# A change to a kernel

A Trainium2 kernel in Tile for eight cores. Each change is traced through the code before it is run; then its result is given, and at the end why.

## The inputs

From the reference program:

~~~python
D_MODEL = 1024
BATCH = 1
SEQ = 512
DEPTH = 2
GRID_W = 64
Q_BLOCK = 128
HEAD_DIM = 64
EPS = 1e-6
A_HEADS = 8
A_KV_HEADS = 2
A_GROUP = A_HEADS // A_KV_HEADS
A_WIDTH = A_HEADS * HEAD_DIM
A_KV_WIDTH = A_KV_HEADS * HEAD_DIM
ROPE_THETA = 10000.0
B_WIDTH = D_MODEL // 2
B_GROUPS = 8
CONV_WIDTH = 31
EVEN_IN = A_WIDTH + 2 * A_KV_WIDTH + 2 * B_WIDTH
EVEN_MIX = A_WIDTH + B_WIDTH
C_HEADS = 8
C_HEAD_DIM = D_MODEL // (2 * C_HEADS)
C_WIDTH = 2 * C_HEADS * C_HEAD_DIM
ODD_IN = 3 * C_WIDTH
REL_BUCKETS = 32
REL_MAX_DIST = 128
MOE_GROUPS = 4
MOE_PER_GROUP = 8
MOE_EXPERTS = MOE_GROUPS * MOE_PER_GROUP
MOE_TOPK = 2
MOE_HIDDEN = 512
MOE_BLOCK = 128
N_EVEN = (DEPTH + 1) // 2
N_ODD = DEPTH // 2
kernel_name = 'hybrid_gqa_conformer_diffattn_hmoe_encoder'
~~~

The reference program's inputs, by name, type and shape, before any split over the cores:

~~~text
x: bfloat16 [1, 512, 1024]
norm_mix: bfloat16 [2, 1024]
norm_ffn: bfloat16 [2, 1024]
norm_final: bfloat16 [1024]
ev_w_in: bfloat16 [1, 1024, 1792]
ev_q_norm: bfloat16 [1, 64]
ev_k_norm: bfloat16 [1, 64]
ev_conv_w: bfloat16 [1, 31, 512]
ev_conv_b: bfloat16 [1, 512]
ev_gn_g: bfloat16 [1, 512]
ev_gn_b: bfloat16 [1, 512]
ev_w_out: bfloat16 [1, 1024, 1024]
od_w_in: bfloat16 [1, 1024, 3072]
od_lam_q1: bfloat16 [1, 64]
od_lam_k1: bfloat16 [1, 64]
od_lam_q2: bfloat16 [1, 64]
od_lam_k2: bfloat16 [1, 64]
od_subln: bfloat16 [1, 128]
od_w_out: bfloat16 [1, 1024, 1024]
rel_bias: bfloat16 [32, 8]
moe_w_group: bfloat16 [2, 1024, 4]
moe_b_group: bfloat16 [2, 4]
moe_w_expert: bfloat16 [2, 1024, 32]
moe_b_expert: bfloat16 [2, 32]
moe_w1: bfloat16 [2, 32, 1024, 512]
moe_w3: bfloat16 [2, 32, 1024, 512]
moe_w2: bfloat16 [2, 32, 512, 1024]
~~~

## The kernel

This version passes the check below. Parts that the changes do not touch are left out, as marked.

~~~python
import math
import numpy as np
import concourse.bass as bass
from concourse import mybir
F32 = mybir.dt.float32
BF = mybir.dt.bfloat16
I32 = mybir.dt.int32
ALU = mybir.AluOpType
ACT = mybir.ActivationFunctionType
AX = mybir.AxisListType
ET = mybir.EngineType
GROUPS = [list(range(8))]
# ... lines 13 to 65 left out
def kernel(tc, ins, outs):
    import ml_dtypes
    nc = tc.nc
    ins = {k: v[tuple(slice(None) for _ in v.shape)] for k, v in ins.items()}
    pin = [False]
# ... lines 71 to 83 left out
    V, S, T, P, D = (Ordered(e) for e in (nc.vector, nc.scalar, nc.tensor, nc.gpsimd, nc.sync))
# ... lines 85 to 94 left out
    with contextlib.ExitStack() as es:
        cpool = es.enter_context(tc.tile_pool(name="consts", bufs=1))
        wpool = es.enter_context(tc.tile_pool(name="weights", bufs=1))
        sp = es.enter_context(tc.tile_pool(name="work", bufs=1))
        sm = es.enter_context(tc.tile_pool(name="small", bufs=1))
        s2p = es.enter_context(tc.tile_pool(name="mid", bufs=2))
        psp = es.enter_context(tc.psum_pool(name="ps", bufs=8))
        def ps(dt=F32):
            return psp.tile([128, 512 if dt == F32 else 1024], dt, tag="ps", name="ps")
        pin[0] = True
        rowa = cpool.tile([8, 128], BF, name="rowa")
        P.dma_start(out=rowa[:], in_=ins["norm_mix"][0:1].rearrange("l (k p) -> (l k) p", p=128))
        rowq = sp.tile([1, 128], BF, name="rowq")
        P.dma_start(out=rowq[:, 0:64], in_=ins["ev_q_norm"])
        P.dma_start(out=rowq[:, 64:128], in_=ins["ev_k_norm"])
        cB = cpool.tile([128, 896], BF, name="cB")
        D.dma_start(out=cB[:], in_=cb_d[:, :])
# ... lines 112 to 116 left out
        D.dma_start(out=wz[:, :, 0:64], in_=win[:, :, bass.ds(pid_sp * 64, 64)])
        D.dma_start(out=wz[:, :, 64:128], in_=win[:, :, bass.ds(kvh * 64 + 512, 64)])
# ... lines 119 to 121 left out
        D.dma_start(out=wz[:, :, 128:192], in_=win[:, :, bass.ds(kvh * 64 + 640, 64)])
        rope = sp.tile([128, 2, 4, 64], F32, tag="f1", name="rope")
        D.dma_start(out=rope[:].rearrange("p a c d -> p (a c d)"), in_=rope_d[:, :])
        cF = cpool.tile([128, 536], F32, name="cF")
        D.dma_start(out=cF[:], in_=cf_d[:, :])
        D.dma_start(out=wz[:, :, 192:256], in_=win[:, :, bass.ds(pid_sp * 64 + 768, 64)])
        D.dma_start(out=wz[:, :, 256:320], in_=win[:, :, bass.ds(pid_sp * 64 + 1280, 64)])
        rows = cpool.tile([36, 128], BF, name="rows")
        V.memset(rows[:], 0.0)
        cw2 = cpool.tile([16, 128], BF, name="cw2")
# ... lines 132 to 137 left out
        wrb = sp.tile([128, 2, 8, 36], BF, tag="xb", name="wrb")
        P.dma_start(out=cw2[0:16, 0:64], in_=ins["ev_conv_w"][0, 0:31:2, :])
        P.dma_start(out=cw2[0:15, 64:128], in_=ins["ev_conv_w"][0, 1:31:2, :])
        P.dma_start(out=rows[33:34, 64:128], in_=ins["ev_gn_g"])
        P.dma_start(out=rows[34:35, 64:128], in_=ins["ev_gn_b"])
        P.dma_start(out=rows[35:36, 64:128], in_=ins["ev_conv_b"])
        D.dma_start(out=rows[0:16, :], in_=ins["norm_mix"].rearrange("l (k p) -> (l k) p", p=128))
        D.dma_start(out=rows[16:32, :], in_=ins["norm_ffn"].rearrange("l (k p) -> (l k) p", p=128))
        D.dma_start(out=rows[32:33, :], in_=ins["od_subln"])
        pin[0] = False
        def after(inst, *deps):
            for d in deps:
                tc.add_manual_dep(inst.ins, d.ins.name,
# ... lines 151 to 153 left out
        def load(which, gate=()):
            for f in which:
                inst = f()
                after(inst, *gate)
                if len(chain) >= 2:
                    after(inst, chain[-2])
                chain.append(inst)
# ... lines 161 to 164 left out
        def moe_loads(l, tiles):
            res = []
            for t, n in zip(tiles, ("moe_w1", "moe_w3", "moe_w2")):
                res.append([
                    (lambda t=t, n=n, g=g: D.dma_start(
                        out=t[:, g],
                        in_=ins[n][l, bass.ds(pid_sp + g * 8, 1)].rearrange("o (k p) n -> p (o k) n", p=128)))
                    for g in range(4)])
            return res
        wout = wpool.tile([128, 8, 1024], BF, tag="wout", name="wout")
        wo = ins["ev_w_out"][0].rearrange("(s r p) n -> s p r n", s=2, p=64)
        moe_w = moe_tiles()
        l1_, l3_, l2_ = moe_loads(0, moe_w)
        pin[0] = True
        load([lambda s=s: D.dma_start(out=wout[s * 64:(s + 1) * 64, :, :], in_=wo[s]) for s in range(2)])
        xown = sp.tile([128, 512], BF, name="xown")
        for dh in range(2):
            D.dma_start(out=xown[dh * 64:(dh + 1) * 64, :],
                        in_=x[0, bass.ds(pid_sp * 64, 64), dh * 512:(dh + 1) * 512])
        rb2 = rowp[:, 0:72].rearrange("o (l n) -> o l n", l=2)
        D.dma_start(out=rb2[:, :, 0:4], in_=ins["moe_b_group"].unsqueeze(0))
        D.dma_start(out=rb2[:, :, 4:36], in_=ins["moe_b_expert"].unsqueeze(0))
        load([l1_[0]])
        for l in range(2):
            D.dma_start(out=wrb[:, l, :, 0:4], in_=ins["moe_w_group"][l].rearrange("(k p) n -> p k n", p=128))
            D.dma_start(out=wrb[:, l, :, 4:36], in_=ins["moe_w_expert"][l].rearrange("(k p) n -> p k n", p=128))
        load([l3_[0]])
        D.dma_start(out=ohs[:], in_=oh_d[:, :])
        D.dma_start(out=rbc[:], in_=ins["rel_bias"])
        for i, n in enumerate(("od_lam_q1", "od_lam_k1", "od_lam_q2", "od_lam_k2")):
            D.dma_start(out=lamv[:, i, :], in_=ins[n])
        D.dma_start(out=rown[:], in_=ins["norm_final"].unsqueeze(0))
        load([l1_[1], l3_[1], l1_[2], l3_[2]])
        pin[0] = False
        identB = cB[:, 0:128]
        identF = cF[:, 0:128]
        flip = [0]
        def evac(out, in_, scale=None):
            flip[0] ^= 1
            if flip[0]:
                if scale is None:
                    V.tensor_copy(out, in_)
                else:
                    V.tensor_scalar(out, in_, scale, None, ALU.mult)
            else:
                if scale is None:
                    S.copy(out, in_)
                else:
                    S.activation(out, in_, ACT.Copy, scale=scale)
        def rsq(ap):
            n = ap.free_size()
            mh = cF[:, 528:528 + n]
            if len(ap.shape) == 3:
                mh = mh.rearrange("p (a b) -> p a b", a=ap.shape[1])
            P.tensor_tensor(ap, ap, mh, ALU.pow)
        def rstd_of(xt):
            junk = sm.tile([128, 512], BF, name="junk")
            ss = sm.tile([128, 1], F32, name="ss")
            S.activation(junk[:], xt, ACT.Square, accum_out=ss[:])
            pq = ps()
            T.matmul(pq[:, 0:1], lhsT=cF[:, 128:256], rhs=ss[:], start=True, stop=True)
            r = sm.tile([128, 1], F32, name="rstd")
            V.tensor_scalar(r[:], pq[:, 0:1], 1e-6, None, ALU.add)
            rsq(r[:])
            return r
        def normalise(pn, pes, smes, ch):
# ... lines 231 to 242 stand in the diff
                n = cc.remote_dma_broadcast_einops(dst, src, remote_sem=r, **kw)
                cc.wait_inc(r, 16, acquire=[dst])
        def warm(n):
            pw = ps()
            was, pin[0] = pin[0], True
# ... lines 248 to 270 stand in the diff
            S.copy(xT[:, :, :, 1, :], pxv)
            msg = sp.tile([128, 512], BF, tag="msg", name="msg")
            V.tensor_scalar(msg[:], x1[:], r[:], None, ALU.mult)
            plg = ps()
            for c in range(4):
                for dh in range(2):
                    T.matmul(plg[:, 0:36], lhsT=xT[:, c, dh].rearrange("p q t -> p (q t)"),
                             rhs=wr[:, l, dh * 4 + c, :], start=(c + dh == 0), stop=(c + dh == 4))
            lg = sm.tile([128, 36], F32, name="lg")
            V.scalar_tensor_tensor(lg[:], plg[:, 0:36], r[:], gbc[:, l * 36:l * 36 + 36], ALU.mult, ALU.add)
            gm = sm.tile([128, 1], F32, name="gm")
            V.reduce_max(gm[:], lg[:, 0:4], axis=AX.X)
# ... lines 283 to 285 left out
            V.scalar_tensor_tensor(em[:].rearrange("p (g i) -> p g i", g=4),
                                   oh[:].unsqueeze(2).to_broadcast([128, 4, 8]), 1e30,
                                   lg[:, 4:36].rearrange("p (g i) -> p g i", g=4), ALU.mult, ALU.add)
            m8 = sm.tile([128, 8], F32, name="m8")
            V.max(m8[:], em[:])
            nm = sm.tile([128, 2], F32, name="nm")
            V.tensor_scalar(nm[:, 0:1], m8[:, 0:1], -1.0, None, ALU.mult)
            V.tensor_scalar(nm[:, 1:2], gm[:], -1.0, None, ALU.mult)
            ee = sm.tile([128, 32], F32, name="ee")
            S.activation(ee[:], em[:], ACT.Exp, bias=nm[:, 0:1])
            ge = sm.tile([128, 4], F32, name="ge")
            gs = sm.tile([128, 1], F32, name="gs")
            S.activation(ge[:], lg[:, 0:4], ACT.Exp, bias=nm[:, 1:2], accum_out=gs[:])
            ex = sm.tile([128, 32], F32, name="ex")
            den = sm.tile([128, 1], F32, name="den")
            V.scalar_tensor_tensor(ex[:], em[:], m8[:, 1:2], ee[:], ALU.is_ge, ALU.mult, accum_out=den[:])
# ... lines 302 to 304 left out
            V.reciprocal(rd[:], dg[:])
            gmsg = sm.tile([128, 32], BF, name="gmsg")
            V.tensor_scalar(gmsg[:], ex[:], rd[:], None, ALU.mult)
            ev = sp.tile([128, 8, 512], BF, tag="bigB", name="ev")
            gev = sm.tile([128, 8, 32], BF, name="gev")
            with tc.collective(replica_groups=GROUPS, shared_outs=[ev[:], gev[:]], sems=2) as cc:
                ra, rb = cc.sems
                cc.remote_dma_broadcast_einops(ev[:], msg[:], remote_sem=ra, repeat="R p f -> S p R f")
# ... lines 313 to 318 stand in the diff
            hk = V.tensor_copy(gl[:], gev[:].rearrange("p r (g i) -> p r g i", g=4)[:, :, :, bass.ds(pid_v, 1)]
                          .rearrange("p r g o -> p r (g o)"))
            hook(hk)
            M = sm.tile([128, 9, 4], BF, name="M")
            V.memset(M[:, 8, :], 0.0)
            V.tensor_scalar(M[:, 0:8, :], gl[:], 0.0, None, ALU.is_gt)
            gt = sm.tile([128, 8], BF, name="gt")
            with nc.allow_low_precision(reason="one nonzero term"):
                V.reduce_sum(gt[:], gl[:], axis=AX.X)
            pp = ps()
            pv = pp[:, 0:36].rearrange("p (r e) -> p r e", e=4)
            T.matmul(pv, lhsT=cB[0:64, 512:640], rhs=M[0:64], start=True, stop=False)
            for R in range(8):
                T.matmul(pv[:, R + 1:9, :], lhsT=cB[0:64, 640:768],
                         rhs=M[0:64, R, :].unsqueeze(1).to_broadcast([64, 8 - R, 4]),
                         start=False, stop=(R == 7))
# ... lines 335 to 339 left out
            V.tensor_tensor(t2[:], rk[:, 0:8, :], cF[:, 256:288].rearrange("p (r e) -> p r e", e=4), ALU.add)
            t3 = sm.tile([128, 8, 4], F32, name="t3")
            V.tensor_tensor(t3[:], t1[:], t2[:], ALU.mult)
            slot = sm.tile([128, 8], F32, name="slot")
            V.reduce_sum(slot[:], t3[:], axis=AX.X)
            oneh = sp.tile([128, 8, 256], BF, tag="oneh", name="oneh")
            for R in range(8):
                V.tensor_scalar(oneh[:, R, :], cB[:, 256:512], slot[:, R:R + 1], None, ALU.is_equal)
            nr4 = sm.tile([128, 4, 4], F32, name="nr4")
            V.tensor_tensor(nr4[:], rk[:, 8, :].unsqueeze(2).to_broadcast([128, 4, 4]),
                            cF[:, 352:368].rearrange("p (e k) -> p e k", e=4), ALU.is_gt)
            nr = sm.tile([128, 4], F32, name="nr")
            V.reduce_sum(nr[:], nr4[:], axis=AX.X)
            cum = sm.tile([128, 5], F32, name="cum")
            V.memset(cum[:, 0:1], 0.0)
            for e in range(4):
                V.tensor_tensor(cum[:, e + 1:e + 2], cum[:, e:e + 1], nr[:, e:e + 1], ALU.add)
            bs = sm.tile([128, 4], F32, name="bs")
            V.tensor_scalar(bs[:], cum[:, 0:4], 128.0, -63.0, ALU.mult, ALU.add)
# ... lines 359 to 361 left out
            V.tensor_tensor(o2[:], rk[:, 0:8, :], bs[:].unsqueeze(1).to_broadcast([128, 8, 4]), ALU.add)
            V.tensor_tensor(o2[:], o2[:], o1[:], ALU.mult)
            ovs = sm.tile([128, 8], F32, name="ovs")
            V.reduce_sum(ovs[:], o2[:], axis=AX.X)
            ej = sm.tile([1, 8, 4], F32, name="ej")
            V.tensor_tensor(ej[:], cum[0:1, 1:5].unsqueeze(1).to_broadcast([1, 8, 4]),
                            cF[0:1, 368:400].rearrange("p (j e) -> p j e", e=4), ALU.is_le)
            ejs = sm.tile([1, 9], F32, name="ejs")
            V.reduce_sum(ejs[:, 0:8], ej[:], axis=AX.X)
# ... lines 371 to 373 left out
            def gather(oh_t, n, xg):
                for c in range(4):
                    pgs = [ps(), ps()]
                    for R in range(8):
                        for dh in range(2):
                            h = slice(dh * 64, dh * 64 + 64)
                            T.matmul(pgs[dh][:, 0:n], lhsT=ev[h, R, c * 128:(c + 1) * 128], rhs=oh_t[h, R, :],
                                     start=(R == 0), stop=(R == 7))
                    for dh in range(2):
                        k = dh * 4 + c
                        evac(xg[:, k, :], pgs[dh][:, 0:n], scale=cols[:, 16 + l * 8 + k:17 + l * 8 + k])
# ... lines 385 to 389 left out
            for sc in range(2):
                po = ps(BF)
                for R in range(8):
                    T.transpose(po[:, R * 64:(R + 1) * 64], oneh[0:64, R, sc * 128:(sc + 1) * 128], identB[0:64, 0:64])
                evac(oneT[:, sc, :], po[:, 0:512])
                for R in range(8):
                    T.matmul(pgs_[:, sc:sc + 1], lhsT=oneh[0:64, R, sc * 128:(sc + 1) * 128], rhs=gt[0:64, R:R + 1],
                             start=(R == 0), stop=(R == 7))
            V.tensor_copy(gsl[:], pgs_[:, 0:2])
            def act_pair(hT, p1, p3, n):
                for o in range(0, n, 256):
                    q = slice(o, o + 256)
                    th = s2p.tile([128, 256], F32, tag="pe0", name="th")
                    S.activation(th[:], p1[:, q], ACT.Tanh, scale=0.5)
                    sg = s2p.tile([128, 256], F32, tag="pe1", name="sg")
                    V.scalar_tensor_tensor(sg[:], th[:], 1.0, p1[:, q], ALU.add, ALU.mult)
# ... lines 406 to 417 left out
            for pr_ in range(2):
                for dh in range(2):
                    py = ps()
                    for m in range(4):
                        for q in range(2):
                            T.matmul(py[q * 64:(q + 1) * 64, :], lhsT=hT[:, pr_ * 2 + q, m, :],
                                     rhs=w2[:, pr_ * 2 + q, m, dh * 512:(dh + 1) * 512],
                                     start=(m == 0), stop=(m == 3))
                    evac(ysl[:, pr_, dh * 512:(dh + 1) * 512], py[:], scale=gsl[:, pr_:pr_ + 1])
            ysrc = sp.tile([128, 8, 512], BF, tag="bigA", name="ysrc")
            for s in range(8):
                pc_ = ps()
                for sc in range(2):
                    for dh in range(2):
                        T.matmul(pc_[dh * 64:(dh + 1) * 64, :], lhsT=oneT[:, sc, s * 64:(s + 1) * 64],
                                 rhs=ysl[:, sc, dh * 512:(dh + 1) * 512], start=(sc == 0), stop=(sc == 1))
                evac(ysrc[:, s, :], pc_[:])
            nrv = nc.values_load(eji[0:1, 8:9], min_val=0, max_val=8,
                                 skip_runtime_bounds_check_because="a core has at most 512 tokens over 4 experts")
            with tc.For_i(0, nrv, 1) as j:
# ... lines 438 to 440 left out
                for R in range(8):
                    V.tensor_scalar(oho[:, R, :], cB[:, 256:384], ovs[:, R:R + 1], None, ALU.is_equal)
                V.tensor_scalar(ovs[:], ovs[:], -128.0, None, ALU.add)
                xo = sp.tile([128, 8, 128], BF, tag="xg", name="xo")
                gather(oho, 128, xo)
                ooT = sp.tile([128, 512], BF, tag="oneT", name="ooT")
                po = ps(BF)
                pgo = ps()
                for R in range(8):
                    T.transpose(po[:, R * 64:(R + 1) * 64], oho[0:64, R, :], identB[0:64, 0:64])
                evac(ooT[:], po[:, 0:512])
                for R in range(8):
                    T.matmul(pgo[:, 0:1], lhsT=oho[0:64, R, :], rhs=gt[0:64, R:R + 1], start=(R == 0), stop=(R == 7))
# ... lines 454 to 456 left out
                for jj, w in enumerate((w1, w3)):
                    for m in range(4):
                        for k in range(8):
                            T.matmul(pht[jj][:, m * 128:(m + 1) * 128],
                                     lhsT=w[:, bass.ds(ee_, 1), k, m * 128:(m + 1) * 128].rearrange("p o n -> p (o n)"),
                                     rhs=xo[:, k, :], start=(k == 0), stop=(k == 7))
# ... lines 463 to 465 left out
                for dh in range(2):
                    py = ps()
                    for m in range(4):
                        T.matmul(py[:], lhsT=ho[:, m, :],
                                 rhs=w2[:, bass.ds(ee_, 1), m, dh * 512:(dh + 1) * 512].rearrange("p o n -> p (o n)"),
                                 start=(m == 0), stop=(m == 3))
                    evac(yo[:, dh * 512:(dh + 1) * 512], py[:], scale=gso[:])
                for s in range(8):
                    pc_ = ps()
                    for dh in range(2):
                        T.matmul(pc_[dh * 64:(dh + 1) * 64, :], lhsT=ooT[:, s * 64:(s + 1) * 64],
                                 rhs=yo[:, dh * 512:(dh + 1) * 512], start=True, stop=True)
                    V.tensor_tensor(ysrc[:, s, :], ysrc[:, s, :], pc_[:], ALU.add)
# ... lines 479 to 489 stand in the diff
        colA = cpool.tile([128, 8], F32, name="colA")
        V.tensor_copy(colA[:], pa[:, 0:8])
        pr = ps()
        T.matmul(pr[:, 0:128], lhsT=cB[0:1, 640:768], rhs=rowq[:], start=True, stop=True)
        gqk = cpool.tile([128, 128], F32, name="gqk")
        V.tensor_copy(gqk[:], pr[:, 0:128])
        wlo = sp.tile([128, 8, 128], BF, tag="xg", name="wlo")
        whi = sp.tile([128, 8, 320], BF, tag="oneh", name="whi")
        for k in range(8):
            S.activation(whi[:, k, 0:128], wz[:, k, 0:128], ACT.Copy, scale=colA[:, k:k + 1])
# ... lines 500 to 503 left out
        def square_x(ch):
            S.activation(junk4[:], xf[:, ch, :], ACT.Square, accum_out=ss4[:, ch:ch + 1])
        hT0 = sp.tile([128, 8, 512], BF, tag="bigB", name="hT0")
        for k in range(8):
            px = ps(BF)
            for ch in range(4):
                T.transpose(px[:, ch * 128:(ch + 1) * 128], xf[:, ch, k * 128:(k + 1) * 128], identB)
            if k == 7:
                S.copy(hT0[:, k, :], px[:, 0:512])
            else:
                V.tensor_copy(hT0[:, k, :], px[:, 0:512])
            if k in (1, 3, 5):
                square_x(k // 2)
        V.tensor_tensor(whi[:, :, 128:192], wz[:, :, 128:192], colA[:].unsqueeze(2).to_broadcast([128, 8, 64]),
                        ALU.mult)
        rg = cpool.tile([128, 4, 2, 64], F32, tag="rg", name="rg")
        rs = cpool.tile([128, 4, 2, 64], F32, name="rs")
        for i in range(2):
            gi = gqk[:, i * 64:(i + 1) * 64]
            P.tensor_tensor(rg[:, :, i, :], rope[:, 0], gi.unsqueeze(1).to_broadcast([128, 4, 64]), ALU.mult)
            g4 = gi.rearrange("p (h s j) -> p h s j", h=2, s=2)
            r4 = rope[:, 1].rearrange("p c (h s j) -> p c h s j", h=2, s=2)
            o4 = rs[:, :, i, :].rearrange("p c (h s j) -> p c h s j", h=2, s=2)
            for s in range(2):
# ... lines 528 to 533 stand in the diff
            pz, c = pzs[ch // 2], ch % 2
            for k in range(8):
                T.matmul(pz[:, c * 192:(c + 1) * 192], lhsT=hT0[:, k, ch * 128:(ch + 1) * 128],
                         rhs=whi[:, k, 0:192], start=(k == 0), stop=False)
                T.matmul(pz[:, c * 192:c * 192 + 128], lhsT=hT0[:, k, ch * 128:(ch + 1) * 128],
# ... lines 539 to 547 stand in the diff
        rs4 = sm.tile([128, 4], F32, name="rs4")
        V.tensor_scalar(rs4[:], ss4[:], 1.0 / 1024, 1e-6, ALU.mult, ALU.add)
        ep4 = sm.tile([128, 4], F32, name="ep4")
        V.tensor_scalar(ep4[:], rs4[:], 1e-6, None, ALU.mult)
        rsq(rs4[:])
        prx = ps()
        for ch in range(4):
            T.matmul(prx[:, ch * 128:(ch + 1) * 128], lhsT=rs4[:, ch:ch + 1].to_broadcast([128, 128]), rhs=identF,
                     start=True, stop=True)
        warm(6)
        mixs = sp.tile([128, 512], BF, tag="mixs", name="mixs")
        hp = sp.tile([128, 544], BF, name="hp")
        P.memset(hp[:], 0.0)
        qk = sp.tile([128, 4, 5, 64], BF, tag="ysl", name="qk")
        vt = sp.tile([128, 4, 64], BF, name="vt")
        zs = [pz[:, 0:384].rearrange("p (c a d) -> p c a d", c=2, a=3) for pz in pzs]
        st = []
        def rope_a(g):
            z, c0 = zs[g], g * 2
            sq = sm.tile([128, 2, 2, 64], F32, tag="sq%d" % g, name="sq")
            S.activation(sq[:], z[:, :, 0:2, :], ACT.Square)
            s2 = sm.tile([128, 2, 2], F32, tag="s2%d" % g, name="s2")
            V.reduce_sum(s2[:], sq[:], axis=AX.X)
            rq = sm.tile([128, 2, 2], F32, tag="rq%d" % g, name="rq")
            V.scalar_tensor_tensor(rq[:], s2[:], 1.0 / 64, ep4[:, c0:c0 + 2].unsqueeze(2).to_broadcast([128, 2, 2]),
                                   ALU.mult, ALU.add)
            rsq(rq[:])
            st.append((sq, rq))
        def rope_b(g):
            z, c0 = zs[g], g * 2
            ta = sm.tile([128, 2, 2, 64], F32, tag="ta%d" % g, name="ta")
            V.tensor_tensor(ta[:], z[:, :, 0:2, :], rg[:, c0:c0 + 2], ALU.mult)
            tb = st[g][0]
            for c in range(2):
                zz = z[:, c, 0:2, :].rearrange("p a (h s j) -> p (a h) s j", h=2, s=2)
                sv = rs[:, c0 + c].rearrange("p a (h s j) -> p (a h) s j", h=2, s=2)
                tv = tb[:, c].rearrange("p a (h s j) -> p (a h) s j", h=2, s=2)
                for s in range(2):
# ... lines 586 to 596 stand in the diff
            for c in range(2):
                S.activation(vt[:, g * 2 + c, :], zs[g][:, c, 2, :], ACT.Copy, scale=rs4[:, g * 2 + c:g * 2 + c + 1])
        qT = sp.tile([128, 3, 512], BF, tag="qkT", name="qT")
        def qk_transpose(g):
            for a in (1, 0, 2):
                m = 128 if a < 2 else 64
                px = ps(BF)
                for c in range(2):
                    T.transpose(px[0:m, c * 128:(c + 1) * 128],
                                qk[:, g * 2 + c, 2 * a:min(2 * a + 2, 5), :].rearrange("p a d -> p (a d)"), identB)
                (S.copy if a == 1 else V.tensor_copy)(qT[0:m, a, g * 256:(g + 1) * 256], px[0:m, 0:256])
        rope_a(0)
        t0_ = rope_b(0)
# ... lines 610 to 636 stand in the diff
        pT = sp.tile([128, 4, 512], BF, tag="xg", name="pT")
        pn = sp.tile([128, 4, 512], BF, tag="oneh", name="pn")
        pSs = []
        for ch in range(4):
            pS = ps()
            T.matmul(pS[:], lhsT=qT[:, 0, ch * 128:(ch + 1) * 128], rhs=qT[:, 1, :], start=True, stop=False)
# ... lines 643 to 686 stand in the diff
        rv = sp.tile([128, 512], F32, tag="f3", name="rv")
        V.scalar_tensor_tensor(hc[H, :], hc[H, :], gnh[H, 0:1], prb[H, :], ALU.mult, ALU.mult)
        S.activation(rv[H, :], hc[H, :], ACT.Tanh, bias=gnh[H, 1:2])
# ... lines 690 to 695 stand in the diff
        exchange(mix[:], mixs[:].rearrange("p (s t) -> p s t", s=8), rearrange="R p S t -> S p R t")
        gbc = cpool.tile([128, 72], F32, name="gbc")
        pr2 = ps()
        T.matmul(pr2[:, 0:72], lhsT=cB[0:1, 640:768], rhs=rowp[:], start=True, stop=True)
        V.tensor_copy(gbc[:], pr2[:, 0:72])
        wr = cpool.tile([128, 2, 8, 36], F32, name="wr")
        for l in range(2):
            P.tensor_tensor(wr[:, l], wrb[:, l],
                            cols[:, 16 + l * 8:24 + l * 8].unsqueeze(2).to_broadcast([128, 8, 36]), ALU.mult)
        def w1hook(mm):
            load([l1_[3], l3_[3]], gate=(mm,))
        def w2hook(mm):
# ... lines 708 to 715 stand in the diff
            for i in range(2):
                pb = ps()
                T.matmul(pb[0:1, :], lhsT=rbc[:], rhs=ohs[:, i * 512:(i + 1) * 512], start=True, stop=True)
                S.copy(bv[:, i * 512:(i + 1) * 512], pb[0:1, :])
            P.dma_start(out=bvec_d[:, :], in_=bv[:])
            lp = sm.tile([1, 2, 64], F32, name="lp")
            V.tensor_tensor(lp[:], lamv[:, 0:4:2, :], lamv[:, 1:4:2, :], ALU.mult)
            ls = sm.tile([1, 2], F32, name="ls")
            V.reduce_sum(ls[:], lp[:], axis=AX.X)
            le = sm.tile([1, 2], F32, name="le")
            S.activation(le[:], ls[:], ACT.Exp)
            nl = sm.tile([1, 1], F32, name="nl")
            V.scalar_tensor_tensor(nl[:], le[:, 1:2], -LAM_INIT, le[:, 0:1], ALU.add, ALU.subtract)
            pl = ps()
            T.matmul(pl[:, 0:1], lhsT=cF[0:1, 400:528], rhs=nl[:], start=True, stop=True)
            nlam = cpool.tile([128, 1], F32, name="nlam")
            V.tensor_copy(nlam[:], pl[:, 0:1])
            gfin = cpool.tile([128, 512], F32, tag="rg", name="gfin")
            pg = ps()
            for dh in range(2):
                T.matmul(pg[dh * 64:(dh + 1) * 64, :], lhsT=cB[0:1, 640:704],
                         rhs=rown[:, dh * 512:512 + dh * 512], start=True, stop=True)
            S.copy(gfin[:], pg[:])
            toep = cpool.tile([128, 896], BF, tag="cw", name="toep")
# ... lines 740 to 755 stand in the diff
        hsrc = sp.tile([128, 4, 2, 64], BF, name="hsrc")
        V.tensor_tensor(hsrc[:], px[:, 0:512].rearrange("p (c h t) -> p c h t", c=4, h=2),
                        cols[:, 8:16].rearrange("p (h c) -> p c h", h=2).unsqueeze(3).to_broadcast([128, 4, 2, 64]),
                        ALU.mult)
        hall = sp.tile([128, 8, 512], BF, tag="bigA", name="hall")
        exchange(hall[:], hsrc[:].rearrange("p c h t -> p (c h t)"), repeat="R p f -> S p R f")
        h5 = hall[:].rearrange("p r (k t) -> p r k t", k=8)
# ... lines 763 to 768 stand in the diff
            for k in range(8):
# ... lines 770 to 777 stand in the diff
            for k in range(8):
# ... lines 779 to 840 stand in the diff
        for dh in range(2):
            D.dma_start(out=ov[dh], in_=fall[dh * 64:(dh + 1) * 64, :, :])
~~~

## The check

Each version is built for the chip and then run in the instruction-level simulator with its race detector on. The run must end, and the outputs must be finite and agree with the reference within bounds. A version can fail by a data race, a semaphore race, a deadlock, NaN or inf, wrong values, a read of memory that it has not written, or a refusal by the build. The simulator fills memory that was never written with NaN and refuses most reads of bytes that still belong to an earlier tile. Tile gives a tile its slot at its first write; tiles of one tag take their slots in the order in which the code first writes them, while other ready work may be reordered; a deadlock over slots is found when the kernel is built. The race detector takes semaphore waits and drains, with what follows from them, as order. Queue order serves between TensorE's matmuls and transposes, except in the row-tile case below; on another engine it does not order a compute instruction's write after an earlier compute instruction's read, whatever the distance. It also counts as data races, when nothing orders them, two engines on one PSUM bank and 32-partition quadrant, reads included; two matmuls from different row tiles of one tiling mode into one bank and quadrant; and two Pool instructions in which different Q7 cores both read or both write the same 16 partitions, the cores being counted from each operand's start partition. A wait on an engine's compute instruction covers its earlier compute instructions. Most reads of SBUF or PSUM bytes last written under another tensor's name are refused, padding included.

## Change 1, to the kernel above

~~~diff
--- before.py
+++ after.py
@@ -231,12 +231,6 @@
             rse = s2p.tile([128, 1], F32, name="rse")
             V.reciprocal(rse[:], smes[ch][:])
             V.tensor_scalar(pn[:, ch, :], pes[ch][:], rse[:], None, ALU.mult)
-        def transpose_p(pT, pn, kcs):
-            for kc in kcs:
-                px = ps(BF)
-                for ch in range(4):
-                    T.transpose(px[:, ch * 128:(ch + 1) * 128], pn[:, ch, kc * 128:(kc + 1) * 128], identB)
-                evac(pT[:, kc, :], px[:, 0:512])
         def exchange(dst, src, **kw):
             with tc.collective(replica_groups=GROUPS, shared_outs=[dst], sems=1) as cc:
                 (r,) = cc.sems
@@ -248,23 +242,25 @@
             for _ in range(n):
                 T.matmul(pw[:], lhsT=identB, rhs=cB[:, 0:512], start=True, stop=True)
             pin[0] = was
-        def out_proj(mix, wt, xres, name, hook):
-            po = ps()
+        def residual(pd, xres):
+            T.matmul(pd[:], lhsT=identF if xres.dtype == F32 else identB, rhs=xres, start=True, stop=False)
+        def out_proj(mix, wt, po, name, hook):
             for r in range(8):
                 for dh in range(2):
                     mm = T.matmul(po[dh * 64:(dh + 1) * 64, :], lhsT=mix[:, r, :],
-                                  rhs=wt[:, r, dh * 512:(dh + 1) * 512], start=(r == 0), stop=(r == 7))
+                                  rhs=wt[:, r, dh * 512:(dh + 1) * 512], start=False, stop=(r == 7))
                     if r == 0 and dh == 0:
                         hook(mm)
             xo = sp.tile([128, 512], F32, tag=name, name=name)
-            V.tensor_tensor(xo[:], po[:], xres, ALU.add)
+            V.tensor_copy(xo[:], po[:])
             return xo
-        def moe(l, x1, weights, name, hook, extra=None):
+        first_y = [None]
+        def moe(l, x1, px1, weights, name, hook, extra=None):
             w1, w3, w2 = weights
             px = ps()
             for c in range(4):
                 T.transpose(px[:, c * 128:(c + 1) * 128], x1[:, c * 128:(c + 1) * 128], identF)
-            r = rstd_of(x1[:])
+            r = rstd_of(px1[:])
             xT = sp.tile([128, 4, 2, 2, 64], F32, tag="f2", name="xT")
             pxv = px[:].rearrange("p (c h t) -> p c h t", c=4, h=2)
             V.tensor_copy(xT[:, :, :, 0, :], pxv)
@@ -313,6 +309,7 @@
                 cc.remote_dma_broadcast_einops(gev[:], gmsg[:], remote_sem=rb, repeat="R p f -> S p R f")
                 cc.wait_inc(rb, 16, acquire=[gev[:]])
                 cc.wait_inc(ra, 16, acquire=[ev[:]])
+            warm(12)
             if extra is not None:
                 extra()
             gl = sm.tile([128, 8, 4], F32, name="gl")
@@ -479,11 +476,13 @@
             yrec = sp.tile([128, 8, 512], BF, tag="bigB", name="yrec")
             exchange(yrec[:], ysrc[:], rearrange="R p S f -> S p R f")
             psu = ps()
+            residual(psu, x1[:])
+            warm(12)
             for R in range(8):
-                T.matmul(psu[:], lhsT=identB, rhs=yrec[:, R, :], start=(R == 0), stop=(R == 7))
-            x2 = sp.tile([128, 512], F32, tag=name, name=name)
-            V.tensor_tensor(x2[:], psu[:], x1[:], ALU.add)
-            return x2
+                mm = T.matmul(psu[:], lhsT=identB, rhs=yrec[:, R, :], start=False, stop=(R == 7))
+                if R == 0:
+                    first_y[0] = mm
+            return psu
         pin[0] = True
         pa = ps(BF)
         T.transpose(pa[:, 0:8], rowa[:], identB[0:8, 0:8])
@@ -528,6 +527,8 @@
                 for h in range(2):
                     P.tensor_tensor(o4[:, :, h, s, :], r4[:, :, h, s, :],
                                     g4[:, h, 1 - s, :].unsqueeze(1).to_broadcast([128, 4, 16]), ALU.mult)
+        pw_ = ps(BF)
+        T.transpose(pw_[:, 0:16], cw2[:], identB[0:16, 0:16])
         square_x(3)
         pzs = [ps(), ps()]
         for ch in range(4):
@@ -539,9 +540,13 @@
                          rhs=wlo[:, k, :], start=False, stop=(k == 7))
         V.tensor_tensor(whi[:, :, 192:320], wz[:, :, 192:320], colA[:].unsqueeze(2).to_broadcast([128, 8, 128]),
                         ALU.mult)
+        wcol = cpool.tile([128, 16], F32, name="wcol")
+        V.tensor_scalar(wcol[:], pw_[:, 0:16], 0.5, None, ALU.mult)
+        convw = cpool.tile([128, 16, 64], BF, tag="cw", name="convw")
+        V.tensor_tensor(convw[:], cF[:, 288:352].unsqueeze(1).to_broadcast([128, 16, 64]),
+                        wcol[:].unsqueeze(2).to_broadcast([128, 16, 64]), ALU.mult)
         pt = ps(BF)
         T.transpose(pt[:, 0:36], rows[:], identB[0:36, 0:36])
-        T.transpose(pt[:, 64:80], cw2[:], identB[0:16, 0:16])
         pag = ps()
         for k in range(8):
             T.matmul(pag[:], lhsT=whi[:, k, 192:320], rhs=hT0[:, k, :], start=(k == 0), stop=(k == 7))
@@ -586,11 +591,13 @@
                     V.tensor_tensor(tv[:, :, s, :], zz[:, :, 1 - s, :], sv[:, :, s, :], ALU.mult)
             V.tensor_tensor(ta[:], ta[:], tb[:], ALU.add)
             return ta
-        def rope_c(g, ta):
+        def rope_c(g, ta, between=None):
             c0 = g * 2
             V.tensor_tensor(ta[:], ta[:], st[g][1][:].unsqueeze(3).to_broadcast([128, 2, 2, 64]), ALU.mult)
             for (o, i) in ((0, 0), (2, 1)):
                 S.copy(qk[:, c0:c0 + 2, o, :], ta[:, :, i, :])
+            if between is not None:
+                between()
             V.tensor_tensor(qk[:, c0:c0 + 2, 1:5:3, :], ta[:], qk[:, c0:c0 + 2, 0:3:2, :], ALU.subtract)
             S.copy(qk[:, c0:c0 + 2, 3, :], ta[:, :, 1, :])
         def vcopy(g):
@@ -610,27 +617,25 @@
         rope_a(1)
         cols = cpool.tile([128, 36], F32, name="cols")
         V.tensor_copy(cols[:], pt[:, 0:36])
-        wcol = cpool.tile([128, 16], F32, name="wcol")
-        V.tensor_scalar(wcol[:], pt[:, 64:80], 0.5, None, ALU.mult)
-        convw = cpool.tile([128, 16, 64], BF, tag="cw", name="convw")
-        P.tensor_tensor(convw[:], cF[:, 288:352].unsqueeze(1).to_broadcast([128, 16, 64]),
-                        wcol[:].unsqueeze(2).to_broadcast([128, 16, 64]), ALU.mult)
         gnh = cpool.tile([128, 2], F32, name="gnh")
         V.tensor_scalar(gnh[:], cols[:, 33:35], 0.5, None, ALU.mult)
         rope_c(0, t0_)
         t1_ = rope_b(1)
-        vcopy(0)
         agc = sp.tile([128, 512], F32, tag="f3", name="agc")
         S.copy(agc[:], pag[:])
         rx = sp.tile([128, 512], F32, tag="f2", name="rx")
         S.copy(rx[:], prx[:])
         P.tensor_tensor(agc[:], agc[:], rx[:], ALU.mult)
+        vcopy(0)
         qk_transpose(0)
         warm(4)
-        rope_c(1, t1_)
-        qk_transpose(1)
         thg = sp.tile([64, 512], F32, tag="f1", name="thg")
         S.activation(thg[:], agc[64:128, :], ACT.Tanh, scale=0.5)
+        def conv_in():
+            V.scalar_tensor_tensor(hp[0:64, 15:527], thg[:], 1.0, agc[0:64, :], ALU.add, ALU.mult)
+            P.tensor_copy(hp[64:128, 14:526], hp[0:64, 15:527])
+        rope_c(1, t1_, conv_in)
+        qk_transpose(1)
         vcopy(1)
         pc = ps()
         T.matmul(pc[64:128, 0:1], lhsT=cF[64:128, 288:352], rhs=cols[64:128, 35:36], start=True, stop=True)
@@ -643,44 +648,51 @@
             T.matmul(pS[:], lhsT=qT[0:64, 0, ch * 128:(ch + 1) * 128], rhs=qT[0:64, 2, :], start=False, stop=True)
             pSs.append(pS)
         H = slice(64, 128)
+        cbc = cpool.tile([128, 1], F32, name="cbc")
+        V.tensor_copy(cbc[64:128, :], pc[64:128, 0:1])
+        H = slice(64, 128)
+        pcv = ps()
+        for j in range(16):
+            T.matmul(pcv[H, :], lhsT=convw[:, j, :], rhs=hp[:, 2 * j:2 * j + 512], start=(j == 0), stop=(j == 15))
+        po = ps()
+        def attend(ch, eng):
+            px = ps(BF)
+            for kc in range(4):
+                T.transpose(px[:, kc * 128:(kc + 1) * 128], pn[:, ch, kc * 128:(kc + 1) * 128], identB)
+            eng(pT[:, ch, :], px[:, 0:512])
+            for kc in range(4):
+                T.matmul(po[0:64, ch * 128:(ch + 1) * 128], lhsT=vt[:, kc, :], rhs=pT[:, ch, kc * 128:(kc + 1) * 128],
+                         start=(kc == 0), stop=(kc == 3))
         pes, smes = [], []
-        for ch in range(4):
-            mx = s2p.tile([128, 1], F32, name="mx")
-            V.reduce_max(mx[:], pSs[ch][:], axis=AX.X)
-            nmx = s2p.tile([128, 1], F32, name="nmx")
-            V.tensor_scalar(nmx[:], mx[:], -0.125, None, ALU.mult)
-            pe = s2p.tile([128, 512], BF, tag="pe0", name="pe")
-            sme = s2p.tile([128, 1], F32, name="sme")
-            S.activation(pe[:], pSs[ch][:], ACT.Exp, bias=nmx[:], scale=0.125, accum_out=sme[:])
-            pes.append(pe)
-            smes.append(sme)
-            if ch == 0:
-                cbc = cpool.tile([128, 1], F32, name="cbc")
-                V.tensor_copy(cbc[64:128, :], pc[64:128, 0:1])
-                V.scalar_tensor_tensor(hp[0:64, 15:527], thg[:], 1.0, agc[0:64, :], ALU.add, ALU.mult)
-                P.tensor_copy(hp[64:128, 14:526], hp[0:64, 15:527])
-                pcv = ps()
-                for j in range(16):
-                    T.matmul(pcv[H, :], lhsT=convw[:, j, :], rhs=hp[:, 2 * j:2 * j + 512], start=(j == 0), stop=(j == 15))
-            else:
+        hc = sp.tile([128, 512], F32, tag="f2", name="hc")
+        sqc = sp.tile([128, 512], BF, tag="sqc", name="sqc")
+        rcv = sm.tile([128, 4], F32, name="rcv")
+        pvr = ps()
+        prb = ps()
+        for ch in range(5):
+            if ch < 4:
+                mx = s2p.tile([128, 1], F32, name="mx")
+                V.reduce_max(mx[:], pSs[ch][:], axis=AX.X)
+                nmx = s2p.tile([128, 1], F32, name="nmx")
+                V.tensor_scalar(nmx[:], mx[:], -0.125, None, ALU.mult)
+                pe = s2p.tile([128, 512], BF, tag="pe0", name="pe")
+                sme = s2p.tile([128, 1], F32, name="sme")
+                S.activation(pe[:], pSs[ch][:], ACT.Exp, bias=nmx[:], scale=0.125, accum_out=sme[:])
+                pes.append(pe)
+                smes.append(sme)
+            if ch == 3:
+                S.activation(sqc[H, :], pcv[H, :], ACT.Square, bias=cbc[H, :])
+                for c in range(4):
+                    T.matmul(pvr[:, c:c + 1], lhsT=sqc[H, c * 128:(c + 1) * 128], rhs=cB[H, 768:769],
+                             start=True, stop=True)
+            if ch:
                 normalise(pn, pes, smes, ch - 1)
-        normalise(pn, pes, smes, 3)
-        hc = sp.tile([128, 512], F32, tag="f2", name="hc")
-        S.activation(hc[H, :], pcv[H, :], ACT.Identity, bias=cbc[H, :])
-        sqc = sp.tile([128, 512], BF, tag="sqc", name="sqc")
-        S.activation(sqc[H, :], pcv[H, :], ACT.Square, bias=cbc[H, :])
-        transpose_p(pT, pn, range(0, 2))
-        pvr = ps()
-        for ch in range(4):
-            T.matmul(pvr[:, ch:ch + 1], lhsT=sqc[H, ch * 128:(ch + 1) * 128], rhs=cB[H, 768:769], start=True, stop=True)
-        rcv = sm.tile([128, 4], F32, name="rcv")
-        V.tensor_scalar(rcv[:], pvr[:, 0:4], 1e-5, None, ALU.add)
-        rsq(rcv[:])
-        transpose_p(pT, pn, range(2, 4))
-        po = ps()
-        for kc in range(4):
-            T.matmul(po[0:64, :], lhsT=vt[:, kc, :], rhs=pT[:, kc, :], start=(kc == 0), stop=(kc == 3))
-        prb = ps()
+            if ch == 4:
+                V.tensor_scalar(rcv[:], pvr[:, 0:4], 1e-5, None, ALU.add)
+                rsq(rcv[:])
+                S.activation(hc[H, :], pcv[H, :], ACT.Identity, bias=cbc[H, :])
+            if ch:
+                attend(ch - 1, V.tensor_copy if ch == 4 else S.copy)
         for ch in range(4):
             T.matmul(prb[H, ch * 128:(ch + 1) * 128], lhsT=rcv[:, ch:ch + 1].to_broadcast([128, 64]), rhs=identF,
                      start=True, stop=True)
@@ -690,6 +702,8 @@
         V.tensor_scalar(hc[H, :], hc[H, :], gnh[H, 1:2], None, ALU.add)
         S.copy(mixs[0:64, :], po[0:64, :])
         V.scalar_tensor_tensor(mixs[H, :], rv[H, :], 1.0, hc[H, :], ALU.add, ALU.mult)
+        po_ = ps()
+        residual(po_, xown[:])
         warm(12)
         pin[0] = False
         mix = sp.tile([128, 8, 64], BF, tag="mix", name="mix")
@@ -708,8 +722,7 @@
             load(l2_
                  + [lambda i=i: D.dma_start(out=wod[:, :, i * 128:(i + 1) * 128],
                                             in_=wodd[:, :, bass.ds(pid_sp * 128 + i * 1024, 128)]) for i in range(3)]
-                 + [lambda: D.dma_start(out=wout1[:], in_=ins["od_w_out"][0].rearrange("(r p) n -> p r n", p=128))],
-                 gate=(mm,))
+                 , gate=(mm,))
         late = {}
         def late_constants():
             bv = sp.tile([1, 1024], BF, tag="qkT", name="bv")
@@ -740,16 +753,21 @@
             bsrc = bvec_d[:, :]
             P.dma_start(out=toep[:], in_=bass.AP(bsrc.tensor, 0, [[1, 128], [1, 896]]))
             late.update(toep=toep, nlam=nlam, gfin=gfin)
-        x1 = out_proj(mix, wout, xown[:], "x1", w1hook)
+        x1 = out_proj(mix, wout, po_, "x1", w1hook)
         wod = wpool.tile([128, 8, 384], BF, tag="wz", name="wod")
         wodd = ins["od_w_in"][0].rearrange("(k p) n -> p k n", p=128)
         wout1 = wpool.tile([128, 8, 1024], BF, tag="wout", name="wout1")
-        x2 = moe(0, x1, moe_w, "x2", w2hook, late_constants)
+        px2 = moe(0, x1, po_, moe_w, "x2", w2hook, late_constants)
         moe_w1 = moe_tiles()
         m1_, m3_, m2_ = moe_loads(1, moe_w1)
-        r = rstd_of(x2[:])
+        x2 = sp.tile([128, 512], F32, tag="x2", name="x2")
+        hk = V.tensor_copy(x2[:], px2[:])
+        wo1 = ins["od_w_out"][0].rearrange("(r p) n -> p r n", p=128)
+        load([lambda h=h: D.dma_start(out=wout1[:, h * 4:h * 4 + 4, :], in_=wo1[:, h * 4:h * 4 + 4, :])
+              for h in range(2)], gate=(first_y[0],))
+        r = rstd_of(px2[:])
         xb = sp.tile([128, 512], BF, tag="xb", name="xb")
-        V.tensor_scalar(xb[:], x2[:], r[:], None, ALU.mult)
+        V.tensor_scalar(xb[:], px2[:], r[:], None, ALU.mult)
         px = ps(BF)
         for c in range(4):
             T.transpose(px[:, c * 128:(c + 1) * 128], xb[:, c * 128:(c + 1) * 128], identB)
@@ -763,6 +781,8 @@
         def wk(k, i):
             c, dh = k // 2, k % 2
             return wod[:, dh * 4 + c, i * 128:(i + 1) * 128]
+        pin[0] = True
+        warm(12)
         qkT = sp.tile([128, 2, 512], BF, tag="qkT", name="qkT")
         for i in range(2):
             pz = ps()
@@ -770,8 +790,20 @@
                 mm = T.matmul(pz[:].rearrange("p (r t) -> p r t", r=8), lhsT=wk(k, i), rhs=h5[:, :, k, :],
                               start=(k == 0), stop=(k == 7))
                 if i == 0 and k == 0:
-                    load([m1_[0], m3_[0], m1_[1], m3_[1], m1_[2], m3_[2]], gate=(mm,))
-            evac(qkT[:, i, :], pz[:])
+                    load([m1_[0], m3_[0], m1_[1], m3_[1], m1_[2], m3_[2], m1_[3]], gate=(mm,))
+            (S.copy if i == 0 else V.tensor_copy)(qkT[:, i, :], pz[:])
+        pSs = {}
+        def scores(ch):
+            pSs[ch] = [ps(), ps()]
+            for c in range(2):
+                h = slice(c * 64, c * 64 + 64)
+                T.matmul(pSs[ch][c][:], lhsT=qkT[h, 0, ch * 128:(ch + 1) * 128], rhs=qkT[h, 1, :],
+                         start=True, stop=False)
+            for c in range(2):
+                T.matmul(pSs[ch][c][:], lhsT=cB[:, 128:256], rhs=late["toep"][:, 384 - 128 * ch:896 - 128 * ch],
+                         start=False, stop=True)
+        scores(0)
+        scores(1)
         vd = sp.tile([128, 4, 128], BF, name="vd")
         pvv = ps()
         for c4 in range(4):
@@ -779,62 +811,100 @@
                 for q in range(2):
                     T.matmul(pvv[q * 64:(q + 1) * 64, c4 * 128:(c4 + 1) * 128], lhsT=h5[:, c4 * 2 + q, k, :],
                              rhs=wk(k, 2), start=(k == 0), stop=(k == 7))
-        S.copy(vd[:].rearrange("p c d -> p (c d)"), pvv[:])
         pT = sp.tile([128, 4, 512], BF, tag="xg", name="pT1")
         pn = sp.tile([128, 4, 512], BF, tag="oneh", name="pn1")
-        for ch in range(4):
-            pes, rss = [], []
-            pSs = [ps(), ps()]
+        on = sp.tile([128, 4, 128], BF, tag="sqc", name="on")
+        sqj = sp.tile([128, 128], F32, tag="f3", name="sqj")
+        mixs1 = sp.tile([128, 512], BF, tag="mixs", name="mixs1")
+        w4 = {}
+        scal = sm.tile([128, 64], F32, name="scal")
+        def small(key):
+            w4[key] = scal[:, len(w4):len(w4) + 1]
+            return w4[key]
+        def maxes(ch):
             for c in range(2):
-                h = slice(c * 64, c * 64 + 64)
-                T.matmul(pSs[c][:], lhsT=qkT[h, 0, ch * 128:(ch + 1) * 128], rhs=qkT[h, 1, :], start=True, stop=False)
+                V.reduce_max(small(("mx", ch, c)), pSs[ch][c][:], axis=AX.X)
             for c in range(2):
-                T.matmul(pSs[c][:], lhsT=cB[:, 128:256], rhs=late["toep"][:, 384 - 128 * ch:896 - 128 * ch],
-                         start=False, stop=True)
-            for c in range(2):
-                mx = s2p.tile([128, 1], F32, name="mx")
-                V.reduce_max(mx[:], pSs[c][:], axis=AX.X)
-                nmx = s2p.tile([128, 1], F32, name="nmx")
-                V.tensor_scalar(nmx[:], mx[:], -0.125, None, ALU.mult)
-                pe = s2p.tile([128, 512], BF, tag="pe%d" % c, name="pe")
-                sme = s2p.tile([128, 1], F32, tag="sme%d" % c, name="sme")
-                S.activation(pe[:], pSs[c][:], ACT.Exp, bias=nmx[:], scale=0.125, accum_out=sme[:])
-                rse = s2p.tile([128, 1], F32, tag="rse%d" % c, name="rse")
-                V.reciprocal(rse[:], sme[:])
-                if c == 1:
-                    V.tensor_tensor(rse[:], rse[:], late["nlam"][:], ALU.mult)
-                pes.append(pe)
-                rss.append(rse)
-            p2 = s2p.tile([128, 512], BF, name="p2")
-            V.tensor_scalar(p2[:], pes[1][:], rss[1][:], None, ALU.mult)
-            V.scalar_tensor_tensor(pn[:, ch, :], pes[0][:], rss[0][:], p2[:], ALU.mult, ALU.add)
-        transpose_p(pT, pn, range(4))
+                V.tensor_scalar(small(("nm", ch, c)), w4["mx", ch, c], -0.125, None, ALU.mult)
+        pes = {}
+        def expo(ch, c):
+            pes[ch, c] = s2p.tile([128, 512], BF, tag="pe%d" % c, name="pe")
+            S.activation(pes[ch, c][:], pSs[ch][c][:], ACT.Exp, bias=w4["nm", ch, c], scale=0.125,
+                         accum_out=small(("se", ch, c)))
+        def ratio(ch):
+            V.reciprocal(small(("re", ch, 1)), w4["se", ch, 1])
+            V.scalar_tensor_tensor(small(("ra", ch, 1)), w4["re", ch, 1], late["nlam"][:], w4["se", ch, 0],
+                                   ALU.mult, ALU.mult)
+            V.reciprocal(small(("re", ch, 0)), w4["se", ch, 0])
+        def combine(ch):
+            S.activation(pes[ch, 1][:], pes[ch, 1][:], ACT.Copy, scale=w4["ra", ch, 1])
+            (V if ch == 3 else P).tensor_tensor(pn[:, ch, :], pes[ch, 0][:], pes[ch, 1][:], ALU.add)
+        def attend1(ch, eng):
+            px = ps(BF)
+            for kc in range(4):
+                T.transpose(px[:, kc * 128:(kc + 1) * 128], pn[:, ch, kc * 128:(kc + 1) * 128], identB)
+            eng(pT[:, ch, :], px[:, 0:512])
+            for kc in range(4):
+                T.matmul(poo[:, ch * 128:(ch + 1) * 128], lhsT=pT[:, ch, kc * 128:(kc + 1) * 128], rhs=vd[:, kc, :],
+                         start=(kc == 0), stop=(kc == 3))
+        def subln(ch):
+            o = poo[:, ch * 128:(ch + 1) * 128]
+            S.activation(sqj[:], o, ACT.Square, scale=w4["re", ch, 0], accum_out=small(("ss", ch, 0)))
+            V.tensor_scalar(small(("sv", ch, 0)), w4["ss", ch, 0], 1.0 / 128, 1e-5, ALU.mult, ALU.add)
+            rsq(w4["sv", ch, 0])
+        def subln2(ch):
+            o = poo[:, ch * 128:(ch + 1) * 128]
+            V.tensor_scalar(on[:, ch, :], o, w4["sv", ch, 0], w4["re", ch, 0], ALU.mult, ALU.mult)
+            T.transpose(pot[:, ch * 128:(ch + 1) * 128], on[:, ch, :], identB)
+        maxes(0)
+        expo(0, 0)
+        expo(0, 1)
+        S.copy(vd[:].rearrange("p c d -> p (c d)"), pvv[:])
+        scores(2)
+        maxes(1)
+        ratio(0)
+        expo(1, 0)
+        combine(0)
+        expo(1, 1)
+        maxes(2)
+        ratio(1)
+        scores(3)
         poo = ps()
-        for ch in range(4):
-            for kc in range(4):
-                T.matmul(poo[:, ch * 128:(ch + 1) * 128], lhsT=pT[:, kc, ch * 128:(ch + 1) * 128], rhs=vd[:, kc, :],
-                         start=(kc == 0), stop=(kc == 3))
-        sqo = sp.tile([128, 4, 128], F32, tag="f3", name="sqo")
-        S.activation(sqo[:].rearrange("p c d -> p (c d)"), poo[:], ACT.Square)
-        so = sm.tile([128, 4], F32, name="so")
-        V.reduce_sum(so[:], sqo[:], axis=AX.X)
-        V.tensor_scalar(so[:], so[:], 1.0 / 128, 1e-5, ALU.mult, ALU.add)
-        rsq(so[:])
-        on = sp.tile([128, 4, 128], BF, tag="sqc", name="on")
-        V.tensor_tensor(on[:], poo[:].rearrange("p (c d) -> p c d", c=4), so[:].unsqueeze(2).to_broadcast([128, 4, 128]),
-                        ALU.mult)
+        attend1(0, V.tensor_copy)
+        expo(2, 0)
+        combine(1)
+        expo(2, 1)
+        maxes(3)
+        ratio(2)
+        attend1(1, V.tensor_copy)
+        subln(0)
+        expo(3, 0)
+        combine(2)
+        expo(3, 1)
         pot = ps(BF)
-        for ch in range(4):
-            T.transpose(pot[:, ch * 128:(ch + 1) * 128], on[:, ch, :], identB)
-        mixs1 = sp.tile([128, 512], BF, tag="mixs", name="mixs1")
+        subln2(0)
+        subln(1)
+        ratio(3)
+        combine(3)
+        attend1(2, S.copy)
+        subln2(1)
+        subln(2)
+        attend1(3, V.tensor_copy)
+        subln2(2)
+        subln(3)
+        subln2(3)
         V.tensor_scalar(mixs1[:], pot[:, 0:512], cols[:, 32:33], 1.0 - LAM_INIT, ALU.mult, ALU.mult)
+        po1 = ps()
+        residual(po1, x2[:])
+        warm(8)
+        pin[0] = False
         mix1 = sp.tile([128, 8, 64], BF, tag="mix", name="mix1")
         exchange(mix1[:], mixs1[:].rearrange("p (s t) -> p s t", s=8), rearrange="R p S t -> S p R t")
-        x3 = out_proj(mix1, wout1, x2[:], "x1", lambda mm: load([m1_[3], m3_[3], m2_[0]], gate=(mm,)))
-        x4 = moe(1, x3, moe_w1, "x2", lambda mm: load(m2_[1:], gate=(mm,)))
-        r = rstd_of(x4[:])
+        x3 = out_proj(mix1, wout1, po1, "x1", lambda mm: load([m3_[3], m2_[0]], gate=(mm,)))
+        px4 = moe(1, x3, po1, moe_w1, "x2", lambda mm: load(m2_[1:], gate=(mm,)))
+        r = rstd_of(px4[:])
         fo = sp.tile([128, 512], BF, tag="xb", name="fo")
-        V.scalar_tensor_tensor(fo[:], x4[:], r[:], late["gfin"][:], ALU.mult, ALU.mult)
+        V.scalar_tensor_tensor(fo[:], px4[:], r[:], late["gfin"][:], ALU.mult, ALU.mult)
         fall = sp.tile([128, 8, 512], BF, tag="bigA", name="fall")
         exchange(fall[:], fo[:], repeat="R p f -> S p R f")
         ov = outs[0][0].rearrange("(r t) (h f) -> h t r f", t=64, h=2)
~~~

### Trace

**Step 1. Inventory.**
- `transpose_p` goes.
- `residual` opens a PSUM group with an identity matmul; `out_proj` accumulates on it; `moe` takes `px1` and returns `psu`.
- A `warm(12)` follows the moe collective and another follows the residual.
- `cw2` is transposed into its own bank `pw_`; `convw` moves from P to V.
- `rope_c` gains `between`; `vcopy(0)`, `thg` and the `hp` writes move.
- Even attention goes per query chunk through `attend`, with the convolution statistics interleaved.
- `wout1` loads in halves, gated on `first_y[0]`; `m1_[3]` moves forward.
- Odd attention becomes a pinned pipeline over `scal`, `pes`, `poo`, `pot`.
- The last lines read `px4` from PSUM.

**Step 2. Residual groups.** Does `start=False` in `out_proj` find its bits set? `T.matmul(pd[:], ... start=True, stop=False)` writes 128 partitions by 512 columns, so all four quadrants are cleared and then set. The matmuls r=0, dh=0 and dh=1 write partitions 0-63 and 64-127 and add; r=3 adds; r=7 stops. `warm` writes another tile, hence another bank. Every contraction is K=128, so no two row tiles meet in the bank. Operand dtypes match inside each matmul: `xown` is BF with `identB`, `x1` and `x2` are F32 with `identF`. The sum equals the old `tensor_tensor` add.

**Step 3. PSUM read by two engines.** `V.tensor_copy(xo[:], po[:])` and, through `rstd_of(px1[:])`, `S.activation(junk[:], xt, ACT.Square...)` read one bank. The Trainium skill's PSUM page counts reads against reads as a collision. Both go through one tile, and Tile serializes two engines on one bank within a tensor, so a semaphore separates them. The same holds for `x2` against the Square on `px2`, and for `xb`. `fo` has one PSUM tensor, `px4`, with `gfin` in SBUF, which VectorE allows.

**Step 4. conv weights.** `pw_[:, 0:16]` is written by the transpose of `cw2` (16 by 128) and read by `wcol` times 0.5, as `pt[:, 64:80]` was. `convw` has inputs `cF` and `wcol`, both starting at partition 0 and both F32 SBUF, legal on V. `cols` still reads `pt[:, 0:36]`, which is written.

**Step 5. hp on Pool.** The copy `P.tensor_copy(hp[64:128, 14:526], hp[0:64, 15:527])` moves partitions across Q7 cores. Is it ordered with Pool neighbours? Before it, `P.tensor_tensor(agc...)` feeds `thg` on S and the V write of `hp[0:64]`, which the copy reads; that wait on V follows Pool's agc work, and it covers earlier Pool instructions, the memset of `hp` included. After it the next Pool work is `rsq(rcv[:])`, which needs `pvr`, then `sqc`, then `pcv`, then the `hp` copy. Both sides are closed by semaphores. `thg` in tag f1 follows `rope`, last read by P in building `rg` and `rs`.

**Step 6. Even loop.**
- ch=0: exp 0 only.
- ch=1: exp 1, `normalise(0)`, `attend(0)`.
- ch=2: exp 2 takes the slot of pe 0, already read by `normalise(0)`.
- ch=3: exp 3, `sqc`, `pvr`, `normalise(2)`, `attend(2)`.
- - ch=4: `normalise(3)`, `rcv`, `hc`, `attend(3)`.

`normalise` writes `pn[:, ch, :]` from `pes[ch]`. In `attend`, `px[:, kc*128...]` holds keys by queries, so `pT[:, ch, kc*128...]` against `vt[:, kc, :]` gives values by queries in `po[0:64, ch*128...]`, which is right. Each group of four ends before the next `start` clears bits in that bank, so finished data stays.

Banks: four pS, `pcv`, and `pc` until `cbc`; by the first `attend` pS 0 is released, and `px`, `po`, later `pvr`, `prb` fit eight. `hc` in f2 is first written after `rx` was read by P; `rv` in f3 after `agc` was read for `hp`.

**Step 7. Odd algebra.** Old: pn = pe0/se0 + pe1·nlam/se1. New: `ra` = re1·nlam·se0, so pn' = se0·pn. `subln` squares o' with scale re0, giving o², then mean plus 1e-5, then the power; `on` multiplies o' by sv and re0. Equal up to rounding. `small` evaluates `len(w4)` before inserting: columns 0, 1, and so on. Per chunk there are mx 2, nm 2, se 2, re 2, ra 1, ss 1, sv 1, eleven in all; 44 of 64. Each column is written by the instruction that names it before any use: `ratio(0)` follows `expo(0, 1)`, and `subln(0)` follows `ratio(0)`.

**Step 8. Odd slots and order.** Do pinned queues form a cycle? First writes: pw, pz0, pz1, s00, s01, s10, s11, pvv fill eight. `scores(2)` needs two: pw and pz0, the latter freed by the S copy. `scores(3)` takes pz1 and s00, the latter freed by `expo(0, 0)`. `px` and `poo` take s01 and pvv, freed by S work that stands earlier. Even with s10, s11, s20, s21, s30, s31 held, those two make eight.

For the second `px`, V's copy in `attend1(0)` frees the first; it needs `combine(0)` on P, which needs S before `expo(1, 1)`. S then reaches `expo(2, 0)`: its pe0 slot is pe(0,0), freed by P's `combine(0)`. `subln(0)` on S needs the `poo` matmuls of `attend1(1)`, which need V's copy after `ratio(2)`, which needs `expo(2, 1)`, earlier on S. `expo(3, 0)` needs `combine(1)`, which stands on P before `rsq` of chunk 0. `pot` and the third and fourth `px` find banks of chunks 1 and 2 free. Every edge points backwards in program order; no cycle appears.

**Step 9. poo shared.** T writes chunk 2 while V and S read chunks 0 and 1 of the same bank. These accesses are one tile, so same-bank pairs are serialized in program order: `attend1(1)`, `subln(0)`, `subln2(0)`, `subln(1)`, `attend1(2)`. `combine` on P touches SBUF only.

**Step 10. Loads.** `wout1` halves cover r 0-3 and 4-7. The gate `first_y[0]` is set inside `moe(0, ...)` before the load. The old `wout` was last read in the first `out_proj`. `m1_` is issued 0, 1, 2, 3; `m3_[3]` and `m2_[0]` then `m2_[1:]` follow, so every expert weight is still loaded once. Pinned code now stands on both sides of the dynamic loop; the lines of `Ordered` are left out, and the load chain already names instructions across it.

**Step 11. Forecast.** No fault was found in the printed lines. The riskiest new access is the `poo` bank, read by S and V between T writes; it closes by being one tile, `poo = ps()`, with Tile's bank tracking. The residual risk is the unseen ordering helper across the loop. The version is expected to pass.

Verdict before the run: it passes the check (chance of passing: 80 in 100).

### Result

The version passed the check.

## Why change 1 passed

A near version deadlocked:

~~~text
concourse.bass_interp.DeadlockException: Deadlock detected!
Tile re_1851 (needed by I-1852, InstReciprocal from kernel.py::79) is waiting for a slot of tag 're0' of pool 'mid' (bufs=2); all of that tag's slots are held by re_1790, re_1812.
If the tiles on a line above must be live at the same time, raise bufs= for their tag or give some of them another tag.
Core 0, ins I-1858, InstTensorCopy from kernel.py::79 deadlocked waiting for instruction I-1852, InstReciprocal from kernel.py::79 to start in instruction I-1858
Core 0, ins I-1859, InstMatmult from kernel.py::79 deadlocked waiting for instruction I-1858, InstTensorCopy from kernel.py::79 to complete in instruction I-1859
[cut]
~~~

From that version to this one:

~~~diff
--- before.py
+++ after.py
@@ -818,24 +818,25 @@
         mixs1 = sp.tile([128, 512], BF, tag="mixs", name="mixs1")
         w4 = {}
+        scal = sm.tile([128, 64], F32, name="scal")
         def small(key):
-            w4[key] = s2p.tile([128, 1], F32, tag=key[0] + str(key[2]), name=key[0])
-            return w4[key][:]
+            w4[key] = scal[:, len(w4):len(w4) + 1]
+            return w4[key]
         def maxes(ch):
             for c in range(2):
                 V.reduce_max(small(("mx", ch, c)), pSs[ch][c][:], axis=AX.X)
             for c in range(2):
-                V.tensor_scalar(small(("nm", ch, c)), w4["mx", ch, c][:], -0.125, None, ALU.mult)
+                V.tensor_scalar(small(("nm", ch, c)), w4["mx", ch, c], -0.125, None, ALU.mult)
         pes = {}
         def expo(ch, c):
             pes[ch, c] = s2p.tile([128, 512], BF, tag="pe%d" % c, name="pe")
-            S.activation(pes[ch, c][:], pSs[ch][c][:], ACT.Exp, bias=w4["nm", ch, c][:], scale=0.125,
+            S.activation(pes[ch, c][:], pSs[ch][c][:], ACT.Exp, bias=w4["nm", ch, c], scale=0.125,
                          accum_out=small(("se", ch, c)))
         def ratio(ch):
-            V.reciprocal(small(("re", ch, 1)), w4["se", ch, 1][:])
-            V.scalar_tensor_tensor(small(("ra", ch, 1)), w4["re", ch, 1][:], late["nlam"][:], w4["se", ch, 0][:],
+            V.reciprocal(small(("re", ch, 1)), w4["se", ch, 1])
+            V.scalar_tensor_tensor(small(("ra", ch, 1)), w4["re", ch, 1], late["nlam"][:], w4["se", ch, 0],
                                    ALU.mult, ALU.mult)
-            V.reciprocal(small(("re", ch, 0)), w4["se", ch, 0][:])
+            V.reciprocal(small(("re", ch, 0)), w4["se", ch, 0])
         def combine(ch):
-            S.activation(pes[ch, 1][:], pes[ch, 1][:], ACT.Copy, scale=w4["ra", ch, 1][:])
+            S.activation(pes[ch, 1][:], pes[ch, 1][:], ACT.Copy, scale=w4["ra", ch, 1])
             (V if ch == 3 else P).tensor_tensor(pn[:, ch, :], pes[ch, 0][:], pes[ch, 1][:], ALU.add)
         def attend1(ch, eng):
@@ -849,10 +850,10 @@
         def subln(ch):
             o = poo[:, ch * 128:(ch + 1) * 128]
-            S.activation(sqj[:], o, ACT.Square, scale=w4["re", ch, 0][:], accum_out=small(("ss", ch, 0)))
-            V.tensor_scalar(small(("sv", ch, 0)), w4["ss", ch, 0][:], 1.0 / 128, 1e-5, ALU.mult, ALU.add)
-            rsq(w4["sv", ch, 0][:])
+            S.activation(sqj[:], o, ACT.Square, scale=w4["re", ch, 0], accum_out=small(("ss", ch, 0)))
+            V.tensor_scalar(small(("sv", ch, 0)), w4["ss", ch, 0], 1.0 / 128, 1e-5, ALU.mult, ALU.add)
+            rsq(w4["sv", ch, 0])
         def subln2(ch):
             o = poo[:, ch * 128:(ch + 1) * 128]
-            V.tensor_scalar(on[:, ch, :], o, w4["sv", ch, 0][:], w4["re", ch, 0][:], ALU.mult, ALU.mult)
+            V.tensor_scalar(on[:, ch, :], o, w4["sv", ch, 0], w4["re", ch, 0], ALU.mult, ALU.mult)
             T.transpose(pot[:, ch * 128:(ch + 1) * 128], on[:, ch, :], identB)
         maxes(0)
~~~

The weakest point is how long each `re` value of index 0 must live. `ratio(ch)` writes it, while `subln(ch)` and `subln2(ch)` read it much later. In the pinned order `ratio(0)`, `ratio(1)` and `ratio(2)` all precede `subln2(0)`, so three such values are live together.

The near version gave each its own tile, `tag=key[0] + str(key[2])`, in `mid` with `bufs=2`. Its message says `re_1851` waits for tag `re0`, held by `re_1790` and `re_1812`; these are likely chunks 2, 0 and 1. The first holder is released only after `subln2(0)`, which stands behind `I-1852` on VectorE. Through `subln(0)` it also needs the `poo` matmuls of `attend1(1)`. Those are likely `I-1859`, which waits for the copy `I-1858`, which waits for the reciprocal `I-1852` to start. The cycle closes.

`scal = sm.tile([128, 64], F32, name="scal")` removes that edge: one tile, and every key gets a fresh column through `len(w4)`. Eleven columns per chunk over four chunks make 44 of 64, so no statistic waits for another's release.

The deciding rule comes from the message: a tile waits while all slots of its tag are held. The order comes from the code.

On a chip. No chip run of this version is shown, and a pass in the simulator leaves that open.

The trace in hindsight. Steps 7 and 8 decided it: step 7 counts 44 of 64 columns, each with its own key, and step 8 follows the pinned order through the PSUM and `pe0` slots and finds no cycle. The recount agrees: 11 columns per chunk, and the six score banks plus `px` and `poo` make eight.

The trace did not say that three `re` values of index 0 are live before `subln2(0)`, the need that stopped the near version; its column count covers it without naming it.

Step 10 rested on the left-out lines of `Ordered`. The pass settles that doubt, and the bank sharing in step 9, for the build and simulator only.

To carry over. When a loop is unrolled into a hand-ordered pipeline, count for each small per-chunk value how many are written before the first one's last reader in the pinned order, and compare that with the `bufs` of its tag.
